# Hybrid gated delta-rule and short-convolution layers with a gated feed-forward

A Trainium2 kernel in Tile, and a series of changes to it. Each change is traced through the code, then its result is given.

Each layer projects a normalised activation, held in two halves of 512 tokens, through TensorE with every operand split into a high and a low part, three matmuls per k step in `mm3`. Token-mixing work that follows a projection is queued as generators with a lag, and `tick()`, called once per matmul inside `proj`, counts the lags down. `ba()` computes the gates and stores the cumulative decay to the DRAM tile `gd`, from which `decay` broadcasts rows back; `sconv` collects its sums of squares in `sc_m`, which `sc_norm` rescales in place and whose reciprocal square roots it stores to `rd`. The feed-forward forms seven block products per pair and accumulates them into `xT`. Semaphores are derived from the order in which the code writes and reads each buffer, and tiles of one tag take that tag's slots in code order.

## The inputs

The reference program's inputs, by name, type and shape:

~~~text
x: float32 [1, 1024, 1024]
norm1_g: float32 [2, 1024]
w_in: float32 [2, 1024, 3592]
dn_conv_w: float32 [2, 4, 1536]
dn_a_log: float32 [2, 4]
dn_dt_bias: float32 [2, 4]
dn_norm_g: float32 [2, 128]
sc_conv_w: float32 [2, 3, 512]
sc_norm_g: float32 [2, 512]
w_out: float32 [2, 1024, 1024]
norm2_g: float32 [2, 1024]
ffn_w_gate: float32 [2, 1024, 2816]
ffn_w_up: float32 [2, 1024, 2816]
ffn_w_down: float32 [2, 2816, 1024]
final_norm_g: float32 [1024]
~~~

## The kernel

This version passes the check below. Parts that the changes do not touch are left out, as marked.

~~~python
from contextlib import ExitStack
import concourse.bass as bass
import concourse.tile as tile
from concourse import mybir
from concourse.masks import make_identity
from concourse._compat import with_exitstack
F32 = mybir.dt.float32
F32R = mybir.dt.float32r
I32 = mybir.dt.int32
AF = mybir.ActivationFunctionType
ALU = mybir.AluOpType
AX = mybir.AxisListType
PSUM = bass.MemoryType.PSUM
DRAM = bass.MemoryType.DRAM
P = 128
T = 1024
D = 1024
KD = D // P
HALF = 512
NH = 4
NC = T // P
DFF = 2816
NF = DFF // P
EPS = 1e-6
BASE = 32
LAG, TOK_LAG, SC_LAG, INV_LAG, GATE_LAG = 6, 36, 30, 110, 10
NHB = 32
QORD = ("P1", "P6", "P5", "P2", "P7", "P3", "P4")
ADDS = {"P1": (0,), "P6": (), "P5": (1, 3), "P2": (0,), "P7": (2, 3), "P3": (1,), "P4": (2,)}
BANKS = ("ch0", "ch1", "o0", "o1", "mm", "mm", "aux", "fx")
BT = {"P1": [("h", "h")] * 4, "P2": [("h", "h")] * 4, "P6": [("h", "h")] * 4, "P5": [("h", "h")] * 4,
      "P7": [("k", "q")] * 4, "P3": [("kdec", "v2")] * 4, "P4": [("U", "Y"), ("U", "Y"), ("row", "A"), ("row", "A")]}
BT2 = {"P1": [("h", "h")] * 3, "P5": [("h", "h")] * 3, "P2": [("h", "h")] * 3, "P6": [("h", "h")] * 3,
       "P7": [("k", "q")] * 3, "P3": [("kdec", "v2")] * 3, "P4": [("k", "q"), ("kdec", "v2"), ("h", "h")]}
STG = ("pre", "h", "pre", "h", "pre", "h")
GJ = 3
NG = 3
def dram_ap(t, offset, dims):
    a = t[:]
    return bass.AP(a.tensor, a.offset + offset, dims)
@with_exitstack
def tile_hybrid(ctx, tc, x, norm1_g, w_in, dn_conv_w, dn_a_log, dn_dt_bias, dn_norm_g,
# ... lines 43 to 45 left out
    V, S, G, PE = nc.vector, nc.scalar, nc.gpsimd, nc.tensor
    dma = nc.sync.dma_start
    DEPTH = norm1_g.shape[0]
    const = ctx.enter_context(tc.tile_pool(name="const", bufs=1))
    ring = ctx.enter_context(tc.tile_pool(name="ring", bufs=4))
    hpool = ctx.enter_context(tc.tile_pool(name="hpool", bufs=NHB))
    wp = ctx.enter_context(tc.tile_pool(name="wp", bufs=1))
    prep_ = ctx.enter_context(tc.tile_pool(name="prep", bufs=3))
    sm = ctx.enter_context(tc.tile_pool(name="sm", bufs=2))
    pp = ctx.enter_context(tc.tile_pool(name="pp", bufs=1, space=PSUM))
    SB = {"y": 2, "z": 4, "k": 4, "q": 4, "row": 2, "eta": 1, "sqp": 1, "kdec": 4, "v2": 4, "U": 4, "A": 4,
          "Y": 4, "ub": 1, "yb": 1, "tb": 1, "X": 1, "R": 2, "rr0": 1, "rr1": 1, "vn0": 1, "vn1": 1, "St": 6}
    PS = {"mm": 2, "fx": 1, "aux": 1, "ch0": 1, "ch1": 1, "o0": 1, "o1": 1}
    def sb(tag, name, shape=(P, HALF), dt=F32):
        if tag == "h":
            return hpool.tile([P, HALF], dt, tag=tag, name=name)
        if tag == "pre":
            t = prep_.tile([P, 16 + HALF], dt, tag=tag, name=name)
            return t[0:shape[0], 0:shape[-1]] if len(shape) == 2 else t[:, 0:HALF].rearrange("p (c i) -> p c i", i=shape[-1])
        return wp.tile(list(shape), dt, tag=tag, bufs=SB[tag], name=name)
    def ps_(tag, name, shape=(P, HALF)):
        return pp.tile(list(shape), F32, tag=tag, bufs=PS[tag], name=name)
    dram = ctx.enter_context(tc.tile_pool(name="dram", bufs=1, space=DRAM))
    ident = const.tile([P, P], F32, name="ident")
    make_identity(nc, ident)
    ones1 = const.tile([P, 1], F32, name="ones1")
    G.memset(ones1, 1.0)
    tri = const.tile([P, P], F32, name="tri")
# ... lines 74 to 78 left out
    cst1 = const.tile([P, n_st1], F32, name="cst1")
    cst2 = const.tile([P, n_st2], F32, name="cst2")
    alog = const.tile([P, DEPTH, NH], F32, name="alog")
    dtb = const.tile([P, DEPTH, NH], F32, name="dtb")
    def c_norm1(l, k):
        return cst1[:, l * 8 + k:l * 8 + k + 1]
    def c_norm2(l, k):
        o = DEPTH * 8 + l * 8 + k
        return cst1[:, o:o + 1]
    def c_conv(l, j, c):
        o = DEPTH * 16 + l * 48 + j * 12 + c
        return cst1[:, o:o + 1]
    def c_og(l, k):
        o = l if k < 4 else DEPTH * 13 + l * 4 + (k - 4)
        return cst2[:, o:o + 1]
    def c_sconv(l, j, g):
        o = DEPTH + l * 12 + j * 4 + g
        return cst2[:, o:o + 1]
    xd = dram.tile([P, KD, T], F32, name="xd")
    od = [[dram.tile([P, HALF], F32, name=f"od{k}_{h}") for h in range(2)] for k in range(KD)]
    gd = dram.tile([32, P], F32, name="gd")
    USZ = 129 * 128
    ud = [dram.tile([4 * 129, 128], F32, name=f"ud{i}") for i in range(NH)]
    yd = [dram.tile([4 * 129, 128], F32, name=f"yd{i}") for i in range(NH)]
    wd = [dram.tile([4 * 129, 128], F32, name=f"wd{i}") for i in range(NH)]
    rd = dram.tile([32, P], F32, name="rd")
    hsd = [{q: dram.tile([P, HALF], F32, name=f"hs{p}_{q}") for q in (QORD if p < NG * GJ else QORD[:1] + QORD[3:4] + QORD[5:])}
           for p in range(NF // 2)]
    NB = P // BASE
    def full_ap(t):
        return dram_ap(t, 0, [[128, 128], [USZ, 4], [1, 128]])
    def diag_ap(t):
        return dram_ap(t, 0, [[USZ // NB, 4 * NB], [128, BASE], [1, BASE]])
    def rsqrt(xin, shape, name, stream):
        y = sm.tile(shape, F32, tag=f"rs_y_{stream}", bufs=2, name=f"y_{name}")
        t = sm.tile(shape, F32, tag=f"rs_t_{stream}", bufs=1, name=f"t_{name}")
        h = sm.tile(shape, F32, tag=f"rs_h_{stream}", bufs=1, name=f"h_{name}")
# ... lines 116 to 127 left out
    def split_w(view, name, kd=KD, w=P, eng=None, tags=None):
        raw = ring.tile([P, kd, w], F32, tag="raw", bufs=3, name=f"raw_{name}")
        dma(raw, view)
        return split_raw(raw, name, eng, tags)
    def split_raw(raw, name, eng=None, tags=None):
        if tags:
            hi, lo = [sb(t, f"{p}_{name}", list(raw.shape), F32R) for t, p in zip(tags, ("hi", "lo"))]
        else:
            hi = ring.tile(list(raw.shape), F32R, tag="whi", bufs=3, name=f"hi_{name}")
            lo = ring.tile(list(raw.shape), F32R, tag="wlo", bufs=3, name=f"lo_{name}")
# ... lines 138 to 141 left out
    def mm3(ps, w, m, n, tick=None):
        for k in range(n):
            for i, j in ((0, 0), (0, 1), (1, 0)):
                last_mm[0] = PE.matmul(ps, lhsT=w(k)[i], rhs=m(k)[j], start=k + i + j == 0, stop=k + i == n).ins
                if tick:
                    tick()
    def hpair(name, k):
        return [hpool.tile([P, HALF], F32R, tag="h", name=f"h{p}_{name}_{k}") for p in ("hi", "lo")]
    def row_r(ssq, name, stream="n"):
        m = sm.tile([P, 4], F32, tag="rr", bufs=2, name=f"rr_{name}")
        V.tensor_scalar(m, ssq, 1.0 / D, EPS, ALU.mult, ALU.add)
        y = sm.tile([P, 4], F32, tag="rowr", bufs=4, name=f"rowr_{name}")
        V.tensor_copy(y, rsqrt(m, [P, 4], name, stream))
        return y
# ... lines 156 to 162 left out
            t = sb("z", f"ht_{name}_{k}")
            V.scalar_tensor_tensor(t, xs(k), gain(k), bc, ALU.mult, ALU.mult)
            S.copy(hi, t)
            (G if k % 2 else V).tensor_tensor(lo, t, hi.bitcast(F32), ALU.subtract)
            res.append((hi, lo))
        return res
    def wsl(w):
        return lambda k: (w[0][:, k, :], w[1][:, k, :])
    XT0 = ["U"] * 4 + ["row", "eta", "row", "sqp"]
    XT1 = ["Y"] * 4 + ["A"] * 4
    pre_w = {}
    def w_in_tile(l, c0, name, w=P):
        key = (l, name)
        if key not in pre_w:
            pre_w[key] = split_w(w_in[l][:, c0:c0 + w].rearrange("(k p) c -> p k c", p=P), name, w=w)
        return pre_w.pop(key)
    def w_in_early(l):
        raw = sm.tile([P, KD, 8], F32, tag="ba_raw", bufs=1, name=f"raw_ba{l}")
        dma(raw, w_in[l][:, 2048:2056].rearrange("(k p) c -> p k c", p=P))
        raws = []
        for c0, name, eng in ((512, f"k{l}_0", G), (0, f"q{l}_0", G), (1024, f"v{l}_0", G)):
            t = ring.tile([P, KD, P], F32, tag="raw", bufs=3, name=f"raw_{name}")
            dma(t, w_in[l][:, c0:c0 + P].rearrange("(k p) c -> p k c", p=P))
            raws.append((t, name, eng))
        def split():
            both = sm.tile([P, KD, 16], F32R, tag="w_ba", bufs=1, name=f"w_ba{l}")
            S.copy(both[:, :, 0:8], raw)
            G.tensor_tensor(both[:, :, 8:16], raw, both[:, :, 0:8].bitcast(F32), ALU.subtract)
            pre_w[l, "ba"] = both
            for t, name, eng in raws:
                pre_w[l, name] = split_raw(t, name, eng)
        return split
    st1 = sb("rr0", "st1", (n_st1, P))
    st2 = sb("rr1", "st2", (n_st2, P))
    xts = []
    for c in range(4):
        xt = sb(("ub", "yb")[c], f"xt_{c}", (P, D)) if c < 2 else \
            ring.tile([P, D], F32, tag=("whi", "wlo")[c - 2], bufs=3, name=f"xt_{c}")
        dma(xt, x[0, c * P:(c + 1) * P, :])
        xts.append(xt)
    split_early = w_in_early(0)
    dma(st1[0:DEPTH * 8, :], norm1_g.rearrange("l (k p) -> (l k) p", p=P))
    dma(st1[DEPTH * 8:DEPTH * 16, :], norm2_g.rearrange("l (k p) -> (l k) p", p=P))
    dma(st1[DEPTH * 16:, :], dn_conv_w.rearrange("l j (c p) -> (l j c) p", p=P))
    dma(st2[0:DEPTH, :], dn_norm_g)
    dma(st2[DEPTH:DEPTH * 13, :], sc_conv_w.rearrange("l j (c p) -> (l j c) p", p=P))
    dma(st2[DEPTH * 13:DEPTH * 17, :], sc_norm_g.rearrange("l (c p) -> (l c) p", p=P))
    dma(st2[DEPTH * 17:, :], final_norm_g.rearrange("(k p) -> k p", p=P))
    dma(alog, bass.AP(dn_a_log.tensor, dn_a_log.offset, [[0, P], [NH, DEPTH], [1, NH]]))
    dma(dtb, bass.AP(dn_dt_bias.tensor, dn_dt_bias.offset, [[0, P], [NH, DEPTH], [1, NH]]))
    xp = [[None, None] for _ in range(4)]
    for c in range(4):
        for kk in range(2):
            xp[c][kk] = sb(("k", "q")[kk], f"xp_{c}_{kk}")
            dma(xp[c][kk], x[0, HALF + c * P:HALF + (c + 1) * P, kk * HALF:(kk + 1) * HALF])
    XTB = ("ch0", "ch1", "o0", "o1")
    xT = [[sb(XT0[k], f"xT0_{k}") for k in range(KD)], [sb(XT1[k], f"xT1_{k}") for k in range(KD)]]
    ss = sm.tile([P, 4], F32, tag="ss0", name="ss0")
    s2x = sm.tile([P, 4, 2], F32, tag="ss1", bufs=1, name="ss1_0")
    for c, xt in enumerate(xts):
        for kk in range(2):
            sq = sb("v2", f"sq0_{c}_{kk}")
            S.activation(sq, xt[:, kk * HALF:(kk + 1) * HALF], AF.Square, accum_out=s2x[:, c, kk:kk + 1])
        for kk in range(2):
            ps = ps_(XTB[(c * 2 + kk) % 4], f"xtp_{c}_{kk}", (P, 4, P))
            for k in range(4):
                PE.transpose(ps[:, k, :], xt[:, (kk * 4 + k) * P:(kk * 4 + k + 1) * P], ident)
            if c == 3 and kk == 0:
                V.tensor_tensor(ss, s2x[:, :, 0], s2x[:, :, 1], ALU.add)
                r = row_r(ss, "n1_0_0")
            for k in range(4):
                V.tensor_copy(xT[0][kk * 4 + k][:, c * P:(c + 1) * P], ps[:, k, :])
    for st, cst, n in ((st1, cst1, n_st1), (st2, cst2, n_st2)):
        ps = ps_("aux", "cps")
        PE.transpose(ps[:, :n], st, ident[:n, :n])
        V.tensor_copy(cst, ps[:, :n])
    split_early()
    h0 = make_h(lambda k: xT[0][k], r, lambda k: c_norm1(0, k), ps_("fx", "bc_n1_0_0"), "n1_0_0")
    for k in range(KD):
        dma(xd[:, k, 0:HALF], xT[0][k])
    def x_half1():
        s2x = sm.tile([P, 4, 2], F32, tag="ss1", bufs=1, name="ss1_1")
        for c in range(4):
            for kk in range(2):
                sq = sb("v2", f"sq1_{c}_{kk}")
                S.activation(sq, xp[c][kk], AF.Square, accum_out=s2x[:, c, kk:kk + 1])
                ps = ps_(XTB[(c * 2 + kk) % 4], f"xtp1_{c}_{kk}", (P, 4, P))
                for k in range(4):
                    PE.transpose(ps[:, k, :], xp[c][kk][:, k * P:(k + 1) * P], ident)
                for k in range(4):
                    S.copy(xT[1][kk * 4 + k][:, c * P:(c + 1) * P], ps[:, k, :])
        ss = sm.tile([P, 4], F32, tag="ss0", name="ss0_1")
        V.tensor_tensor(ss, s2x[:, :, 0], s2x[:, :, 1], ALU.add)
        r = row_r(ss, "n1_0_1")
        h = make_h(lambda k: xT[1][k], r, lambda k: c_norm1(0, k), ps_("fx", "bc_n1_0_1"), "n1_0_1")
        for k in range(KD):
            dma(xd[:, k, HALF:], xT[1][k])
        return h
    h1 = None
    S.activation(alog, alog, AF.Exp)
    zero = sb("kdec", "zero", (P, 4, P))
    G.memset(zero, 0.0)
    for t in yd + wd:
        dma(full_ap(t), zero)
    for l in range(DEPTH):
        if True:
            w_l = w_in[l]
            hs = [h0, h1]
            sh4 = [P, 4, P]
            def aux(name, shape=(P, HALF)):
                return ps_("aux", name, shape)
            def fx(name, shape=(P, HALF)):
                return ps_("fx", name, shape)
            def bank(tag):
                return lambda name, shape: ps_(tag, name, shape)
            def wcols(c0, n=P):
                return w_l[:, c0:c0 + n].rearrange("(k p) c -> p k c", p=P)
            beta = sm.tile([P, NC, NH], F32, tag="beta", name=f"beta{l}", bufs=1)
            gcum = sm.tile([P, NC, NH], F32, tag="gcum", name=f"gcum{l}", bufs=1)
            neta = sm.tile([P, NC, NH], F32, tag="neta", name=f"neta{l}", bufs=1)
            ngl = sm.tile([P, NC, NH], F32, tag="ngl", name=f"ngl{l}", bufs=1)
            def ba():
                nm = f"{l}"
                wba = pre_w.pop((l, "ba"))
                tp2 = fx(f"ba_tp{nm}", (P, NC, 16))
                for half in range(2):
                    ps = ps_("mm", f"ba_ps{nm}_{half}", (16, HALF))
                    for k in range(KD):
                        for p in range(2):
                            PE.matmul(ps, lhsT=wba[:, k, :], rhs=hs[half][k][p], start=k + p == 0, stop=k + p == KD)
                    rows = sb("z", f"ba_rows{nm}_{half}", (16, HALF))
                    S.copy(rows, ps)
                    for c in range(4):
                        PE.transpose(tp2[:, half * 4 + c, :], rows[:, c * P:(c + 1) * P], ident[:16, :16])
                tph = sm.tile([P, NC, 8], F32, tag="ba_tph", bufs=1, name=f"ba_tph{nm}")
                tp = sm.tile([P, NC, 8], F32, tag="ba_tp", bufs=1, name=f"ba_tps{nm}")
                V.tensor_copy(tph, tp2[:, :, 8:16])
                V.tensor_tensor(tp, tp2[:, :, 0:8], tph, ALU.add)
                sh = [P, NC, NH]
                def st(tag):
                    return sm.tile(sh, F32, tag=f"ba_{tag}", bufs=1, name=f"{tag}{nm}")
                e = st("e")
                V.tensor_scalar(e, tp[:, :, 0:NH], -87.0, None, ALU.max)
                S.activation(e, e, AF.Exp, scale=-1.0)
                V.tensor_scalar(e, e, 1.0, None, ALU.add)
                V.reciprocal(beta, e)
                y, w, s, s2, p_ = st("y"), st("w"), st("s"), st("e"), st("p")
                V.tensor_tensor(y, tp[:, :, NH:], dtb[:, l:l + 1, :].broadcast_to(sh), ALU.add)
                S.activation(w, y, AF.Abs)
                S.activation(w, w, AF.Exp, scale=-1.0)
                V.tensor_scalar(s, w, 2.0, None, ALU.add)
                V.reciprocal(s, s)
                V.tensor_tensor(s, s, w, ALU.mult)
                V.tensor_tensor(s2, s, s, ALU.mult)
                V.tensor_scalar(p_, s2, 2.0 / 17, 2.0 / 15, ALU.mult, ALU.add)
                for n in (13, 11, 9, 7, 5, 3, 1):
                    V.tensor_tensor(p_, p_, s2, ALU.mult)
                    V.tensor_scalar(p_, p_, 2.0 / n, None, ALU.add)
                V.tensor_tensor(p_, p_, s, ALU.mult)
                V.scalar_tensor_tensor(y, y, 0.0, p_, ALU.max, ALU.add)
                V.scalar_tensor_tensor(y, y, -1.0, alog[:, l:l + 1, :].broadcast_to(sh), ALU.mult, ALU.mult)
                gps = fx(f"gps{nm}")
                PE.matmul(gps[:, :32], lhsT=tri, rhs=y.rearrange("p c h -> p (c h)"), start=True, stop=True)
                V.tensor_copy(gcum, gps[:, :32].rearrange("p (c h) -> p c h", h=NH))
                gtp = fx(f"gtp{nm}", (32, HALF))
                PE.transpose(gtp[:, :P], gcum.rearrange("p c h -> p (c h)"), ident)
                grow = sm.tile([32, P], F32, tag="grow", bufs=1, name=f"grow{nm}")
                V.tensor_copy(grow, gtp[:, :P])
                dma(gd[:], grow)
                V.tensor_scalar(ngl, gcum, -1.0, None, ALU.mult)
                S.activation(neta, gcum, AF.Exp)
                V.tensor_scalar(neta, neta, -1.0, None, ALU.mult)
            jobs = []
            def spawn(gen, lag=0):
                jobs.append([lag, gen])
            def move(job):
# ... lines 339 to 343 left out
            def tick():
                for job in list(jobs):
                    job[0] -= 1
                    if job[0] <= 0:
                        move(job)
            def drain():
                while jobs:
                    move(min(jobs, key=lambda j: j[0]))
            def proj(w, half, name):
                ps = ps_("mm", f"ps_{name}")
                mm3(ps, wsl(w), lambda k: hs[half][k], KD, tick)
                return ps
            halos = {}
            def halo_of(key):
                if key not in halos:
                    halos[key] = sm.tile([P, 3], F32, tag=f"halo{key}", bufs=1, name=f"halo{key}_{l}")
                return halos[key]
# ... lines 361 to 378 left out
            kvq_w = {}
            def kvq(hd, half, ty):
                c0, ch = {"k": (512, 4), "q": (0, 0), "v": (1024, 8)}[ty]
                if (hd, ty) not in kvq_w:
                    kvq_w[hd, ty] = w_in_tile(l, c0 + hd * P, f"{ty}{l}_{hd}")
                nm = f"{ty}{l}_{hd}_{half}"
                ps = proj(kvq_w[hd, ty], half, nm)
                dst = sb({"v": "z"}.get(ty, ty), f"{ty}T_{nm}")
                conv_silu(ps, ch + hd, f"c{ty}{hd}", half, dst, nm)
                units.setdefault((hd, half), {})[ty] = dst
            def sumsq(ps, dst, nm):
                sq = sb("sqp", f"sq{nm}", sh4)
                for c in range(4):
                    S.activation(sq[:, c, :], ps[:, c, :], AF.Square, accum_out=dst[:, c:c + 1])
            def transposed(src, nm, bank):
                t = bank(nm, sh4)
                for c in range(4):
                    PE.transpose(t[:, c, :], src[:, c * P:(c + 1) * P], ident)
                return t
            def s8(tag, nm, bufs=2, n=8):
                return sm.tile([P, n], F32, tag=f"d_{tag}", bufs=bufs, name=f"{tag}_{nm}")
# ... lines 400 to 406 left out
            def query_tok(hd, half):
                nm = f"{l}_{hd}_{half}"
                qtok = transposed(units[hd, half]["q"], f"qtok_{nm}", fx)
                sumsq(qtok, stat(hd)["ss"][:, 8 + half * 4:12 + half * 4], f"q_{nm}")
            stats_of = {}
            def stat(hd):
                if hd not in stats_of:
                    nm = f"{l}_{hd}"
                    stats_of[hd] = {"ss": s8("ss", nm, 2, 16), "gl": s8("gl", nm, 3)}
                return stats_of[hd]
            def head_stats(hd):
# ... lines 418 to 428 left out
                for half in range(2):
                    units[hd, half].update(d)
            def decay(hd, half):
                nm = f"{l}_{hd}_{half}"
                u = units[hd, half]
                h4 = slice(half * 4, half * 4 + 4)
                row = sb("row", f"row_{nm}", sh4)
                dma(row, dram_ap(gd, (half * 16 + hd) * P, [[0, P], [NH * P, 4], [1, P]]))
                eta = sb("eta", f"eta_{nm}", sh4)
                S.activation(eta, row, AF.Exp)
                V.tensor_copy(stat(hd)["gl"][:, h4], eta[:, :, P - 1])
                kd = s8("kd", nm, 4, 4)
                V.tensor_tensor(kd, row[:, :, P - 1], gcum[:, h4, hd], ALU.subtract)
                S.activation(kd, kd, AF.Exp)
                G.affine_select(out=row, in_=row, compare_op=ALU.is_ge, fill=-1e30, base=0,
                                pattern=[[0, 4], [1, P]], channel_multiplier=-1)
                for c in range(4):
                    S.activation(row[:, c, :], row[:, c, :], AF.Exp, bias=ngl[:, half * 4 + c, hd:hd + 1])
                u.update(row=row, eta=eta, kd=kd)
            def gram(hd, half, slot):
# ... lines 449 to 453 left out
                U = sb("U", f"U_{nm}", sh4)
                A = sb("A", f"A_{nm}", sh4)
# ... lines 456 to 466 left out
            def value_tok(hd, half):
                nm = f"{l}_{hd}_{half}"
                u = units[hd, half]
                h4 = slice(half * 4, half * 4 + 4)
                vtok = transposed(u["v"], f"vtok_{nm}", aux)
                v2 = sb("v2", f"v2_{nm}", sh4)
                V.scalar_tensor_tensor(v2, vtok, 0.5, u["irk"][:, h4].unsqueeze(2).broadcast_to(sh4),
                                       ALU.mult, ALU.mult)
                u["v2"] = v2
            def invert(g):
                B = BASE
# ... lines 478 to 497 left out
            def merge(hd, half, slot):
                nm = f"{l}_{hd}_{half}"
                U = units[hd, half]["U"]
                Y = sb("Y", f"Y_{nm}", sh4)
                X = sb("X", f"X_{nm}", (P, 4, 64))
# ... lines 503 to 510 left out
                R = sb("R", f"R32_{nm}", (P, 4, 32))
# ... lines 512 to 528 left out
                R = sb("R", f"R64_{nm}", (P, 4, 64))
# ... lines 530 to 537 left out
            def chain(g, half):
                hds = (2 * g, 2 * g + 1)
                op = {hd: ps_(f"o{hd % 2}", f"op_{l}_{hd}_{half}", sh4) for hd in hds}
                def chp(hd, n, c):
                    return ps_(f"ch{hd % 2}", f"{n}_{l}_{hd}_{half}_{c}", (P, P))
                for c in range(4):
                    first = half == 0 and c == 0
                    last = half == 1 and c == 3
                    cs = slice(c * P, (c + 1) * P)
                    rr, vn = {}, {}
                    for hd in hds:
                        u = units[hd, half]
                        if first:
                            rr[hd] = u["v2"][:, c, :]
                            continue
                        cp = chp(hd, "kS", c)
                        PE.matmul(cp, lhsT=u["k"][:, cs], rhs=state[hd], start=True, stop=True)
                        rr[hd] = sb(f"rr{hd % 2}", f"rr_{l}_{hd}_{half}_{c}", (P, P))
                        V.scalar_tensor_tensor(rr[hd], cp, neta[:, half * 4 + c, hd:hd + 1], u["v2"][:, c, :],
                                               ALU.mult, ALU.add)
                        PE.matmul(op[hd][:, c, :], lhsT=u["q"][:, cs], rhs=state[hd], start=True, stop=False)
# ... lines 559 to 588 left out
                for i, hd in enumerate(hds):
                    V.scalar_tensor_tensor(mo[:, i * 4:i * 4 + 4], units[hd, half]["s"][:, h4], 0.5, ro[:, i * 4:i * 4 + 4],
                                           ALU.mult, ALU.mult)
                    on = sb("v2", f"on_{nm}_{i}", sh4)
                    for c in range(4):
                        S.activation(on[:, c, :], op[hd][:, c, :], AF.Copy, scale=mo[:, i * 4 + c:i * 4 + c + 1])
# ... lines 595 to 598 left out
            def zproj(hd, half, w):
                nm = f"z{l}_{hd}_{half}"
                ps = proj(w, half, nm)
                th = sb("pre", f"th_{nm}")
                S.activation(th, ps, AF.Tanh, scale=0.5)
                z = sb("z", f"z_{nm}")
                V.scalar_tensor_tensor(z, th, 1.0, ps, ALU.add, ALU.mult)
                units[hd, half]["z"] = z
                gate(hd, half)
            def gate(hd, half):
                u = units[hd, half]
                if "on" not in u or "z" not in u or "gated" in u:
                    return
                u["gated"] = True
                z = u["z"]
                ot = transposed(u["on"].rearrange("p c i -> p (c i)"), f"ot_{l}_{hd}_{half}", aux)
                V.tensor_tensor(z, ot.rearrange("p c i -> p (c i)"), z, ALU.mult)
                dma(od[hd][half][:], z)
            sc_m = sm.tile([P, 4, NC], F32, tag="s_m", bufs=1, name=f"m_sc{l}")
            def sconv(g):
                w = [split_w(wcols(c0 + g * P), f"{t}sc{l}_{g}") for t, c0 in (("c", 2568), ("h", 3080), ("b", 2056))]
                for half in range(2):
                    nm = f"sc{l}_{g}_{half}"
                    pre = sb("pre", f"pre_{nm}", (P, 3 + HALF))
                    halo = halo_of(f"s{g}")
                    if half == 0:
                        G.memset(pre[:, 0:2], 0.0)
                    else:
                        V.tensor_copy(pre[:, 0:2], halo[:, 0:2])
                    m = pre[:, 2:2 + HALF]
                    S.copy(m, proj(w[0], half, f"c{nm}"))
                    V.tensor_tensor(m, proj(w[1], half, f"h{nm}"), m, ALU.mult)
                    if half == 0:
                        V.tensor_copy(halo[:, 0:2], pre[:, HALF:HALF + 2])
                    y = sb("y", f"y_{nm}")
                    S.activation(y, m, AF.Copy, scale=c_sconv(l, 2, g))
                    for j in range(2):
                        V.scalar_tensor_tensor(y, pre[:, j:j + HALF], c_sconv(l, j, g), y, ALU.mult, ALU.add)
                    V.tensor_tensor(y, proj(w[2], half, f"b{nm}"), y, ALU.mult)
                    dma(od[4 + g][half][:], y)
                    def stats_job(y=y, half=half, nm=nm):
                        sumsq(transposed(y, f"sp_{nm}", fx), sc_m[:, g, half * 4:half * 4 + 4], f"_{nm}")
                        yield from ()
                    spawn(stats_job(), SC_LAG)
            def sc_norm():
                nm = f"sc{l}"
                m = sc_m.rearrange("p g c -> p (g c)")
                V.tensor_scalar(m, m, 1.0 / P, EPS, ALU.mult, ALU.add)
                r = rsqrt(m, [P, 32], f"r_{nm}", "s")
                rp = fx(f"rt_{nm}", (32, HALF))
                PE.transpose(rp[:, :P], r, ident)
                rrow = sm.tile([32, P], F32, tag="grow", bufs=1, name=f"rrow_{nm}")
                V.tensor_copy(rrow, rp[:, :P])
                dma(rd[:], rrow)
            def call(fn, *args):
                fn(*args)
                yield from ()
            def head(hd, group):
                order = [(ty, half) for half in range(2) for ty in "kqv"] if hd == 0 else \
                    [(ty, half) for ty in "kqv" for half in range(2)]
                for ty, half in order:
                    if hd == 0 and (ty, half) == ("k", 1):
                        if l == 0:
                            hs[1] = x_half1()
                        ba()
                        decay(0, 0)
                    if ty == "v" and hd + half > 0:
                        decay(hd, half)
                    kvq(hd, half, ty)
                    if ty == "k":
                        spawn(call(key_tok, hd, half), TOK_LAG)
                    elif ty == "q":
                        spawn(call(query_tok, hd, half), TOK_LAG)
                def finish():
                    head_stats(hd)
                    yield 12
                    for half in range(2):
                        gram(hd, half, (hd % 2) * 2 + half)
                        value_tok(hd, half)
                        yield 24
                    if group is not None:
                        spawn(group, 0)
                spawn(finish(), TOK_LAG)
            def group(g):
                yield 12
                invert(g)
                yield INV_LAG
                for half in range(2):
                    for hd in (2 * g, 2 * g + 1):
                        yield from merge(hd, half, (hd % 2) * 2 + half)
                    yield LAG
                    yield from chain(g, half)
            head(0, None)
            head(1, group(0))
            for hd in range(2):
                w = split_w(wcols(1536 + hd * P), f"z{l}_{hd}")
                for half in range(2):
                    zproj(hd, half, w)
            sconv(0)
            head(2, None)
            head(3, group(1))
            for g in range(1, 4):
                sconv(g)
            spawn(call(sc_norm), SC_LAG + 12)
            w = [split_w(wcols(1536 + hd * P), f"z{l}_{hd}") for hd in (2, 3)]
            for half in range(2):
                for i in range(2):
                    zproj(2 + i, half, w[i])
            drain()
        if True:
            last_layer = l + 1 == DEPTH
            def accum_sq(acc, src, d, name):
                if d == 0:
                    S.activation(acc[0], src, AF.Square)
                    return
                sq = sb("z", f"sq_{name}")
                S.activation(sq, src, AF.Square)
                if d + 1 < KD:
                    V.tensor_tensor(acc[0], acc[0], sq, ALU.add)
                else:
                    acc.append(sq)
            def psx(name, shape=(P, HALF)):
                return ps_("fx", name, shape)
            def stats(acc, name):
                sp = psx(f"sp_{name}")
                for c in range(4):
                    for i in range(2):
                        PE.matmul(sp[:, c:c + 1], lhsT=acc[i][:, c * P:(c + 1) * P], rhs=ones1, start=i == 0, stop=i == 1)
                return row_r(sp[:, 0:4], name)
            def split(src, tags, name, eng=V):
                res = []
                for tag, p in zip(tags, ("hi", "lo")):
                    nm = f"{p}_{name}"
                    res.append(hpool.tile([P, HALF], F32R, tag="h", name=nm) if tag == "h"
                               else sb(tag, nm, (P, HALF), F32R))
                S.copy(res[0], src)
                eng.tensor_tensor(res[1], src, res[0].bitcast(F32), ALU.subtract)
                return res
            B = {q: [] for q in QORD}
            cnt = [0, 0, 0]
            class Weights:
                def __init__(self, view, nj, name):
                    self.view, self.nj, self.name = view, nj, name
                    self.m, self.w = [], {}
                    self.load(0)
                    self.split(self.m[0], 2, ("P1", "P2"))
                def load(self, i):
                    self.m.append(ring.tile([P, 2 * self.nj, P], F32, tag="raw", bufs=3, name=f"m{i}_{self.name}"))
                    dma(self.m[i], self.view(i))
                def split(self, src, n, qs):
                    hi = ring.tile([P, n * self.nj, P], F32R, tag="whi", bufs=3, name=f"hi{qs[0]}_{self.name}")
                    lo = ring.tile([P, n * self.nj, P], F32R, tag="wlo", bufs=3, name=f"lo{qs[0]}_{self.name}")
                    S.copy(hi, src)
                    V.tensor_tensor(lo, src, hi.bitcast(F32), ALU.subtract)
                    for i, q in enumerate(qs):
                        self.w[q] = lambda j, i=i: (hi[:, n * j + i, :], lo[:, n * j + i, :])
                def rest(self):
                    for _ in self.parts():
                        pass
                    return self
                def parts(self):
                    self.load(1)
                    m = self.m
                    s = sb(("yb", "ub")[cnt[0] % 2], f"s_{self.name}", (P, 2 * self.nj, P))
                    cnt[0] += 1
                    a11, a12 = [m[0].rearrange("p (j s) c -> p s j c", s=2)[:, i] for i in range(2)]
                    a21, a22 = [m[1].rearrange("p (j s) c -> p s j c", s=2)[:, i] for i in range(2)]
                    s1, s2 = [s.rearrange("p (j s) c -> p s j c", s=2)[:, i] for i in range(2)]
                    G.tensor_tensor(s1, a21, a22, ALU.add)
                    G.tensor_tensor(s2, s1, a11, ALU.subtract)
# ... lines 769 to 776 left out
            def prod(q, w, ops, nj, name):
                ps = ps_(BANKS[cnt[1] % 8], f"{q}_{name}")
                cnt[1] += 1
                mm3(ps, w.w[q], lambda j: ops[q][j], nj)
                return ps
            def gu_view(w, p):
                return lambda i: w[l][:, (2 * p + i) * P:(2 * p + i + 1) * P].rearrange("(k p) c -> p k c", p=P)
            SGT = ("U", "U", "eta", "sqp")
            HDT = ("Y", "Y", "A", "A")
            class GateUp:
                def __init__(self, p, up, sg):
                    self.nm = f"{'u' if up else 'g'}{l}_{p}"
                    self.p, self.up, self.sg = p, up, sg
                    self.w = Weights(gu_view(ffn_w_up if up else ffn_w_gate, p), 4, self.nm)
                    self.ps, self.res, self.u2, self.u4 = {}, [None] * 4, None, None
                def step(self, q):
# ... lines 793 to 797 left out
                    if q == "P2":
                        self.out(0, "P2", self.p1)
                    if self.u2 is None and "P6" in ps:
                        self.u2 = sb("y", f"u2_{nm}")
                        V.tensor_tensor(self.u2, ps["P6"], self.p1, ALU.add)
                    if self.u4 is None and self.u2 is not None and "P5" in ps:
                        self.u4 = sb("z", f"u4_{nm}")
                        V.tensor_tensor(self.u4, ps["P5"], self.u2, ALU.add)
                    if self.u4 is not None:
                        if "P7" in ps and self.res[3] is None:
                            self.out(3, "P7", self.u4)
                            V.tensor_tensor(self.u2, ps["P7"], self.u2, ALU.add)
                        if "P3" in ps and self.res[1] is None:
                            self.out(1, "P3", self.u4)
                        if "P4" in ps and self.res[2] is None:
                            self.out(2, "P4", self.u2)
                def out(self, o, q, u):
# ... lines 815 to 822 left out
            def mat(i):
                return GateUp(i // 2, i % 2, mats[i - 1].res if i % 2 else None)
# ... lines 825 to 841 left out
            def next_wo():
                n = len(wos)
                if n < 2 * KD:
                    d = n % KD
                    wos.append(split_w(w_out[l][:, d * P:(d + 1) * P].rearrange("(k p) c -> p k c", p=P), f"o{l}_{n}"))
# ... lines 847 to 875 left out
                def scaled(k):
                    V.scalar_tensor_tensor(xh[k], xh[k], c_norm2(l, k), bc, ALU.mult, ALU.mult)
# ... lines 878 to 884 left out
                    def opnd(q, j, src, eng=V):
                        B[q].append(split(src, BT[q][j], f"h{q}_{l}_{j}", eng))
# ... lines 887 to 900 left out
            def last_opnds(q):
                for j in range(4):
                    if q == "P4":
                        G.tensor_tensor(hT[0][2 * j + 1], hT[0][2 * j + 1], t2s[j], ALU.subtract)
                    B[q].append(split(hT[0 if q == "P4" else 1][2 * j + 1], BT[q][j], f"h{q}_{l}_{j}", V))
# ... lines 906 to 920 left out
            def staged(src, name):
                t = sb(STG[stage_n[0] % len(STG)], name)
                stage_n[0] += 1
                dma(t, src[:])
                return t
            def bprep(g, q, ops):
                ops[q] = []
                for j in range(GJ):
                    t = staged(hsd[g * GJ + j][q], f"st{q}_{l}_{g}_{j}")
                    ops[q].append(split(t, BT2[q][j], f"d{q}_{l}_{g}_{j}", G if j == 2 else V))
            NP = NF // 2
# ... lines 932 to 951 left out
            def load_x(dp):
                for d in (2 * dp, 2 * dp + 1):
                    for half in range(2):
                        xT[half][d] = sb((XT0, XT1)[half][d], f"xT{l}_{half}_{d}")
                        dma(xT[half][d], xd[:, d, half * HALF:(half + 1) * HALF])
            def xs(k, half, xT=xT):
                return xT[half][k]
            def dn_view(g, dp):
                rows = slice(g * GJ * 2 * P, (g + 1) * GJ * 2 * P)
                return lambda i: ffn_w_down[l][rows, (2 * dp + i) * P:(2 * dp + i + 1) * P].rearrange(
                    "(k p) c -> p k c", p=P)
            u2 = [None] * 4
            def dn_w(n):
                return Weights(dn_view(n // 4, n % 4), GJ, f"d{l}_{n // 4}_{n % 4}").rest()
# ... lines 966 to 968 left out
            for g in range(NG):
                for dp in range(4):
# ... lines 971 to 976 left out
                    for q in QORD:
                        ps = prod(q, ws[n], Bd, GJ, nm)
                        if q == "P1" and g == 0:
                            u2[dp] = sb("z", f"u2_{nm}")
                            S.copy(u2[dp], ps)
                        elif q in ("P1", "P6"):
                            V.tensor_tensor(u2[dp], u2[dp], ps, ALU.add)
                        for o in ADDS[q]:
                            t = xs(2 * dp + o // 2, o % 2)
                            V.tensor_tensor(t, ps, t, ALU.add)
                        if dp == 3 and g + 1 < NG:
                            bprep(g + 1, q, nxt)
                    if g + 1 == NG:
# ... lines 990 to 994 left out
            def end(half, acc):
# ... lines 996 to 1009 left out
                for c in range(4):
                    ts_ = slice(half * HALF + c * P, half * HALF + (c + 1) * P)
                    tl = slice(c * P, (c + 1) * P)
                    xt = ring.tile([P, D], F32, tag="raw", bufs=3, name=f"xo_{half}_{c}")
                    for kk in range(2):
                        ps = ps_(("ch0", "ch1", "o0", "o1")[(c * 2 + kk) % 4], f"fp_{half}_{c}_{kk}", (P, 4, P))
                        for k in range(4):
                            PE.transpose(ps[:, k, :], xg[half][kk * 4 + k][:, tl], ident)
                        xo, pf = xt[:, kk * HALF:(kk + 1) * HALF], ps.rearrange("p k i -> p (k i)")
                        if kk:
                            S.activation(xo, pf, AF.Copy, scale=r[:, c:c + 1])
                        else:
# ... lines 1022 to 1025 left out
            for half in range(2):
                for m in tail:
                    t = staged(hsd[m // 2][("P1", "P2", "P4", "P3")[half * 2 + m % 2]], f"ft{l}_{half}_{m}")
                    hid[half, m] = split(t, (("k", "q"), ("kdec", "v2"))[m % 2] if half else ("h", "h"), f"f{l}_{half}_{m}", G if m % 2 else V)
            wdn = [split_w(ffn_w_down[l][m * P:(m + 1) * P, :].rearrange("p (k c) -> p k c", c=P), f"d{l}_{m}",
                           tags=None if m > tail[0] else ("ub", "yb")) for m in tail]
            acc = [[sb("pre", f"acc1_{l}_{h}")] for h in range(2)]
            xg = [[], []]
            for half in range(2):
                for d in range(KD):
# ... lines 1036 to 1040 left out
                    if last_layer:
                        t = hpool.tile([P, HALF], F32, tag="h", name=f"xg_{half}_{d}")
# ... lines 1043 to 1045 left out
_INS = ['x', 'norm1_g', 'w_in', 'dn_conv_w', 'dn_a_log', 'dn_dt_bias', 'dn_norm_g', 'sc_conv_w',
        'sc_norm_g', 'w_out', 'norm2_g', 'ffn_w_gate', 'ffn_w_up', 'ffn_w_down', 'final_norm_g']
_OUTS = [((1, 1024, 1024), 'float32')]
def kernel(**inputs):
# ... lines 1050 to 1056 left out
    for name in _INS:
        a = _np.ascontiguousarray(inputs[name])
        arrays[f"in_{name}_dram"] = a
        args.append(nc.dram_tensor(f"in_{name}_dram", a.shape, _mybir.dt.from_np(a.dtype), kind="ExternalInput").ap())
    for i, (shape, dtype) in enumerate(_OUTS):
        dt = _mybir.dt.from_np(_np.dtype(dtype))
        args.append(nc.dram_tensor(f"out_{i}_dram", shape, dt, kind="ExternalOutput").ap())
# ... lines 1064 to 1069 left out
~~~

## The check

Each version is built for the chip and then run in the instruction-level simulator with its race detector on. The run must end, and the outputs must be finite and agree with the reference within bounds. A version can fail by a data race (a PSUM bank conflict among them), a semaphore race, a deadlock, NaN or inf, wrong values, a read of memory that it has not written, or a refusal by the build. The simulator fills memory that was never written with NaN and refuses most reads of bytes that still belong to an earlier tile. Tile gives a tile its slot at its first write; tiles of one tag take their slots in the order in which the code first writes them, while other ready work may be reordered; a deadlock over slots is found when the kernel is built.

## Change 1, to the kernel above

~~~diff
--- before.py
+++ after.py
@@ -704,6 +704,8 @@
             for half in range(2):
                 for i in range(2):
                     zproj(2 + i, half, w[i])
+                    if half + i == 0:
+                        sc_norm()
             drain()
         if True:
             last_layer = l + 1 == DEPTH
~~~

The change adds a direct sc_norm() call after the first zproj of the last loop and keeps the spawned one. Two things are to be checked: whether the in-place scaling of sc_m by 1.0 / P and EPS reaches rd applied exactly once per layer, and whether every stats_job has written its columns of sc_m before the direct call reads them.

`V.tensor_scalar(m, m, 1.0 / P, EPS, ALU.mult, ALU.add)` works on a view of `sc_m`, so a second call of `sc_norm` in a layer rescales what the first call left. The spawned call has a lag of `SC_LAG + 12`, which is 42, and 24 ticks of it pass in the first `zproj`. It therefore runs 18 ticks into the next one, after the direct call, and stores to `rd` values that are doubly scaled for every column already written at the direct call. That is one fault, but the direct call comes before it.

`sc_m` has 4 × 8 = 32 columns, and each `stats_job` fills four of them, starting 30 ticks after its spawn. `mm3` ticks once per matmul, so a `proj` over `KD` = 8 gives 24. Jobs up to `sconv(3)` half 0 have at least 72 ticks behind them. The job for g = 3, half 1 has only `zproj(2, 0)`, so 6 ticks remain.

The direct `tensor_scalar` reads all 32 columns while columns 28 to 31 have no earlier write in the code. Tag `s_m` has one slot, so in layer 0 these bytes were never written: the read meets uninitialised memory of `sc_m`.

Verdict: it reads memory that it has not written, or goes out of bounds.

Result: the version read memory that it had not written, or went out of bounds.

~~~text
RuntimeError: Attempt to read data for sbuf tensor m_sc0_458 (id: 98) accessed memory that's partially uninitialized
~~~

## Change 2, to the kernel above

~~~diff
--- before.py
+++ after.py
@@ -661,8 +661,7 @@
                         if l == 0:
                             hs[1] = x_half1()
                         ba()
-                        decay(0, 0)
-                    if ty == "v" and hd + half > 0:
+                    if ty == "v":
                         decay(hd, half)
                     kvq(hd, half, ty)
                     if ty == "k":
@@ -704,6 +703,8 @@
             for half in range(2):
                 for i in range(2):
                     zproj(2 + i, half, w[i])
+                    if half + i == 0:
+                        sc_norm()
             drain()
         if True:
             last_layer = l + 1 == DEPTH
~~~

The change calls decay(0, 0) just before head 0's first v projection instead of right after ba(), and adds a direct sc_norm() call after the first zproj of the last loop beside the spawned one. Two things are to be checked: whether every stats_job precedes the direct read of sc_m, and whether decay(0, 0) reads gcum, ngl and gd after ba() writes them.

The `stats_job` of `sconv(3)` half 1 is spawned with `SC_LAG` = 30, and the one `proj` in `zproj(2, 0)` ticks 8 × 3 = 24 times. Six ticks remain when the direct `sc_norm()` reads `sc_m`, so 4 of its 32 columns are unwritten, and the spawned call would rescale a second time. Both are faults, but that read also waits for sums from `sconv` projections, which follow those of heads 0 and 1 in the two-slot `mm` tag.

For `hd == 0` the order is k, q, v of half 0, then k, q, v of half 1. `ba()` runs at `("k", 1)`, the fourth step; `if ty == "v":` now calls `decay(0, 0)` at the third. Its first access is `dma(row, dram_ap(gd, ...))`, reading rows 0, 4, 8 and 12 of `gd` into 128 partitions.

The only printed write of `gd` is `dma(gd[:], grow)` in `ba()`, later in the code, so no write of `gd` holds the load back. In layer 0 all 128 × 4 × 128 elements come from memory never written, which is NaN, and this happens before `gcum` is combined with `row`.

Verdict: it produces NaN or inf.

Result: the version produced NaN or inf.

~~~text
NonfiniteError: gd_109 has 65536 nan elements, 100%
~~~

## Change 3, to the kernel above

~~~diff
--- before.py
+++ after.py
@@ -699,11 +699,12 @@
             head(3, group(1))
             for g in range(1, 4):
                 sconv(g)
-            spawn(call(sc_norm), SC_LAG + 12)
             w = [split_w(wcols(1536 + hd * P), f"z{l}_{hd}") for hd in (2, 3)]
             for half in range(2):
                 for i in range(2):
                     zproj(2 + i, half, w[i])
+                    if half + i == 0:
+                        sc_norm()
             drain()
         if True:
             last_layer = l + 1 == DEPTH
~~~

The change removes the spawned sc_norm job and calls sc_norm() directly after the first zproj of the last loop. Two things are to be checked: whether the stats_job of sconv(3) for half 1 has written its columns of sc_m before sc_norm reads them, and whether rp takes the single fx slot only after every earlier fx tile's readers have been issued.

`sconv(3)` ends its half 1 with `spawn(stats_job(), SC_LAG)`, a lag of 30. Lags are counted down in `tick()`, which `mm3` calls once per matmul; `zproj(2, 0)` holds one `proj`, 8 × 3 = 24 matmuls. `gate` and the weight loads before it pass no `tick`. Six ticks are left when `sc_norm()` is called, so `sumsq` has not yet been traced for `sc_m[:, 3, 4:8]`.

`V.tensor_scalar(m, m, 1.0 / P, EPS, ALU.mult, ALU.add)` reads all 32 columns of the flattened `sc_m`. Columns 28 to 31 have no earlier writer; the late job becomes a write ordered after this read. `s_m` is a one-slot tag of its own, so in layer 0 those bytes were never written and the read is of partially uninitialised memory. Those columns become rows 28 to 31 of `rd`.

At the second place, `fx` has one slot. `query_tok` and `stats_job` read their `fx` tiles in the call that writes them, and `sc_norm` copies `rp` to `rrow` at once, so `rp` and the pending job take the slot in turn. The missing four columns decide.

Verdict: it reads memory that it has not written, or goes out of bounds.

Result: the version read memory that it had not written, or went out of bounds.

~~~text
RuntimeError: Attempt to read data for sbuf tensor m_sc0_458 (id: 98) accessed memory that's partially uninitialized
~~~
